# A change to a kernel

A Trainium2 kernel in raw Bass. Each change is traced through the code before it is run; then its result is given, and at the end why.

## The inputs

From the reference program:

~~~python
D_MODEL = 1024
BATCH = 1
SEQ = 128
DEPTH = 2
DEC_BATCH = 1
DEC_SEQ = 256
PAST_LEN = 128
GRID_W = 64
N_MIXERS = 2
N_LAYERS_A = (DEPTH + 1) // 2
N_LAYERS_B = DEPTH // 2
HD_A = 64
H_A = D_MODEL // (2 * HD_A)
H_B = 16
HD_B = D_MODEL // H_B
NA_KH = 8
NA_KW = 16
ROPE_BASE = 10000.0
N_GROUPS = 4
EXP_PER_GROUP = 8
N_EXPERTS = N_GROUPS * EXP_PER_GROUP
TOP_K = 2
D_EXPERT = 512
MOE_BLOCK = 128
Q_BLOCK = 128
LN_EPS = 1e-5
DEEPNORM_ALPHA = (2.0 * DEPTH) ** 0.25
DEEPNORM_BETA = (8.0 * DEPTH) ** -0.25
kernel_name = 'hybrid_diffattn_natten_hmoe_prefix_step'
_drawn_inputs = setup_inputs
def setup_inputs(seed: int = 0) -> dict:
    key = jax.random.key(seed)
    ks = jax.random.split(key, 26)
    f32 = jnp.float32
    D = D_MODEL
    def nrm(k, shape, scale):
        return jax.random.normal(k, shape, f32) * scale
    return {
        'x_prompt': nrm(ks[0], (BATCH, SEQ, D), 1.0),
        'x_sample': nrm(ks[1], (DEC_BATCH, DEC_SEQ, D), 1.0),
        'cache_a_k': nrm(ks[2], (DEC_BATCH, N_LAYERS_A, PAST_LEN, 2 * H_A, HD_A), 1.0),
        'cache_a_v': nrm(ks[3], (DEC_BATCH, N_LAYERS_A, PAST_LEN, H_A, 2 * HD_A), 1.0),
        'cache_b_k': nrm(ks[4], (DEC_BATCH, N_LAYERS_B, PAST_LEN, H_B, HD_B), 1.0),
        'cache_b_v': nrm(ks[5], (DEC_BATCH, N_LAYERS_B, PAST_LEN, H_B, HD_B), 1.0),
        'c': nrm(ks[6], (DEC_BATCH, D), 1.0),
        'c_ctx': nrm(ks[7], (D,), 1.0),
        'w_ada': nrm(ks[8], (DEPTH, D, 6 * D), 0.5 * D ** -0.5),
        'b_ada': nrm(ks[9], (DEPTH, 6 * D), 0.02),
        'ln_g': 1.0 + nrm(ks[10], (DEPTH, 2, D), 0.02),
        'ln_b': nrm(ks[11], (DEPTH, 2, D), 0.02),
        'w_qkv_a': nrm(ks[12], (N_LAYERS_A, D, 3 * D), D ** -0.5),
        'lam_a': nrm(ks[13], (N_LAYERS_A, 4, HD_A), 0.1),
        'subln_a': 1.0 + nrm(ks[14], (N_LAYERS_A, 2 * HD_A), 0.02),
        'w_o_a': nrm(ks[15], (N_LAYERS_A, D, D), DEEPNORM_BETA * D ** -0.5),
        'w_qkv_b': nrm(ks[16], (N_LAYERS_B, D, 3 * D), D ** -0.5),
        'rpb_b': nrm(ks[17], (N_LAYERS_B, H_B, 2 * NA_KH - 1, 2 * NA_KW - 1), 0.02),
        'w_o_b': nrm(ks[18], (N_LAYERS_B, D, D), DEEPNORM_BETA * D ** -0.5),
        'w_rg': nrm(ks[19], (DEPTH, D, N_GROUPS), D ** -0.5),
        'b_rg': nrm(ks[20], (DEPTH, N_GROUPS), 0.01),
        'w_re': nrm(ks[21], (DEPTH, D, N_EXPERTS), D ** -0.5),
        'b_re': nrm(ks[22], (DEPTH, N_EXPERTS), 0.01),
        'w_gate': nrm(ks[23], (DEPTH, N_EXPERTS, D, D_EXPERT), D ** -0.5),
        'w_up': nrm(ks[24], (DEPTH, N_EXPERTS, D, D_EXPERT), D ** -0.5),
        'w_down': nrm(ks[25], (DEPTH, N_EXPERTS, D_EXPERT, D), DEEPNORM_BETA * D_EXPERT ** -0.5),
    }
def setup_inputs(seed=0):
    import zlib
    import numpy as np
    out = dict(_drawn_inputs(seed))
    spreads = {}
    factors = {'cache_b_k': 6.238,
     'cache_b_v': 5.197,
     'lam_a': 8.0,
     'subln_a': 31.501,
     'rpb_b': 200.0,
     'b_rg': 54.463,
     'b_re': 64.0}
    for name, (base, spread) in spreads.items():
        noise = np.random.default_rng([zlib.crc32(name.encode()), seed]).standard_normal(out[name].shape)
        drawn = base * np.exp(spread * noise) if base else spread * noise
        out[name] = jnp.asarray(drawn.astype(out[name].dtype))
    for name, factor in factors.items():
        out[name] = (out[name] * factor).astype(out[name].dtype)
    return out
~~~

## The kernel

This version passes the check below. Parts that the changes do not touch are left out, as marked.

~~~python
from contextlib import ExitStack
import math
import numpy as np
import concourse.bass as bass
from concourse import mybir
P = 128
D = 1024
KD = D // P
NT = 3
LAYERS = 2
HEADS = 16
HD = 64
PAIRS = HEADS // 2
NE = 32
NG = 4
EPG = NE // NG
# ... lines 17 to 22 stand in the diff
W = 2 * FW
WD = D // G
NB = (NT * P * TOPK + NE * (BLK - 1)) // BLK
NBX = NB + 2
# ... lines 27 to 31 left out
GRID_W = 64
NA_KH, NA_KW = 8, 16
ROWS = 256 // GRID_W
BM = 6
BREP = 8
SCALE = HD ** -0.5
ALPHA = (2.0 * LAYERS) ** 0.25
# ... lines 39 to 44 left out
I32 = mybir.dt.int32
# ... lines 46 to 48 left out
NTHR = NT * P // BLK
N_CUM = NE + BUFS
C_ID, C_POS, C_TRI, C_ONE, C_IOTA, C_TOK, C_ROPE, C_WIN, C_BASE, C_LOW, C_THR, C_SPARE, C_SKIP, C_PIECE, C_SEL, C_ZERO = np.cumsum(
    [0, P, P, P, P, P, NT, 2 * 2 * 32, GRID_W, N_CUM, NE, NTHR, 1, 1, 1, P]).tolist()
C_N = C_ZERO + P
# ... lines 54 to 60 stand in the diff
    c[p, C_ID + p] = 1.0
    c[:, C_POS:C_POS + P] = p[None, :] % BLK
    c[:, C_TRI:C_TRI + P] = p[:, None] < p[None, :]
# ... lines 64 to 77 left out
    c[:, C_THR:C_THR + NTHR] = BLK * np.arange(NTHR)[None, :]
    c[:, C_BASE:C_BASE + N_CUM] = np.array(BASE)[np.arange(N_CUM) % BUFS][None, :]
    c[:, C_LOW:C_LOW + NE] = np.arange(NE)[None, :] - 1000.0
    c[:, C_SPARE] = TOPK * NT * P + 1 + p % BLK
    c[:, C_SKIP] = 2.0 * NT * P * (p % BLK)
    c[:, C_PIECE] = p // BLK
    for j in range(G):
        c[j, C_SEL + j * BLK:C_SEL + j * BLK + 2] = 1.0
    return c
def backbone_kernel(nc, x_prompt, x_sample, cache_a_k, cache_a_v, cache_b_k, cache_b_v, c, c_ctx,
# ... lines 88 to 91 left out
    with ctx:
        def sb(name, shape, dt=F32):
            return ctx.enter_context(nc.sbuf_tensor(name, shape, dt))
        def overlay(tensors):
            with ExitStack() as s:
                return [s.enter_context(nc.sbuf_tensor(n, shape, dt)) for n, shape, dt in tensors]
        def sem(name):
            return ctx.enter_context(nc.semaphore(name))
        def sem2(name):
            return [sem(f"{name}_{l}") for l in range(LAYERS)]
        cst = sb("cst", [P, C_ZERO])
        x = sb("x", [P, NT, D])
        modb = sb("modb", [P, 4, D])
        wr = sb("wr", [P, LAYERS, KD, NG + NE])
        br = sb("br", [P, LAYERS, NG + NE])
        condr = sb("condr", [P, 2, KD])
        cond = sb("cond", [P, KD, BLK])
        modT = sb("modT", [P, 2, 2, KD])
        lnc = sb("lnc", [P, 2, KD])
        nmr = sb("nmr", [P, NT])
        lamb = sb("lamb", [P, 4 * HD])
        lam = sb("lam", [P, 4])
        negm = sb("negm", [P, 2, 2])
        sums = sb("sums", [P, 2, 2, PAIRS])
        sqs = sb("sqs", [P, 2, 4])
        hvar = sb("hvar", [P, 4])
        hrs = sb("hrs", [P, 2, 4])
        htmp = sb("htmp", [P, 4])
        hpol = sb("hpol", [P, 4])
        subc = sb("subc", [P, KD])
        rsum = sb("rsum", [P, 2 * HEADS])
        st = sb("st", [P, 2, 6])
        mv = sb("mv", [P, NT, 2])
        var = sb("var", [P, 8])
        newt = sb("newt", [P, 8])
# ... lines 127 to 136 stand in the diff
        sb("raw_region", [P, RING * CH])
        qkv, hT, qT, kT, kctx, vctx, o = overlay([
            ("qkv", [P, NT, 3 * D], F32), ("hT", [P, KD, NT * P], F32), ("qT", [P, KD, NT * P], F32),
            ("kT", [P, KD, 4 * P], F32), ("kctx", [P, D], F32), ("vctx", [P, D], F32), ("o", [P, NT, D], F32)])
        sb("large_region", [P, 2 * RING * CH])
# ... lines 142 to 150 stand in the diff
        prob = [hTf[:, 768 * i:768 * (i + 1)].rearrange("p (h n) -> p h n", h=2) for i in range(2)]
        probT = [hTf[:, 768 * (2 + i):768 * (3 + i)].rearrange("p (h n) -> p h n", h=2) for i in range(2)]
        oT = qT
# ... lines 154 to 157 left out
        ps_t = ctx.enter_context(nc.psum_tensor("ps", [P, 8 * 512], F32))
        ps = ps_t[:, :].rearrange("p (b n) -> p b n", b=8)
        def tile_ps(t):
            return ps_t[:, 1024 * t:1024 * (t + 1)]
        ident = cst[:, C_ID:C_ID + P]
        ones = cst[:, C_ONE:C_ONE + P]
        tri = cst[:, C_TRI:C_TRI + P]
        mdram = nc.dram_tensor("mdram", (LAYERS, 2, 6 * D), F32).ap()
        xmod = nc.dram_tensor("xmod", (NT * P, D), F32).ap()
        ybuf = nc.dram_tensor("ybuf", (TOPK * NT * P + BLK, D), F32).ap()
        bpad = nc.dram_tensor("bpad", (2, HEADS * BM, BREP, P), F32).ap()
        ld_small = sem("ld_small")
        ld_x, ld_wr, cond_zero, lnc_ld = sem("ld_x"), sem("ld_wr"), sem("cond_zero"), sem("lnc_ld")
        st_land = [sem(f"st_land{i}") for i in range(RING)]
        st_free = sem("st_free")
        cond_rdy = sem("cond_rdy")
        mt_ps, mt_rdy, hp_act, hp_dve = sem("mt_ps"), sem("mt_rdy"), sem("hp_act"), sem("hp_dve")
        mbias_ld = sem("mbias_ld")
        mblk_saved = [sem(f"mblk_saved{i}") for i in range(2)]
        mblk_ev = sem("mblk_ev")
        mod_ld, mod_used, lnb_ld = sem("mod_ld"), sem("mod_used"), sem("lnb_ld")
        lam_rdy = sem("lam_rdy")
        pad_done, x2_done = sem("pad_done"), sem("x2_done")
        bias_ld, bias_rdy = sem("bias_ld"), sem("bias_rdy")
        ld_cond = sem("ld_cond")
        out_done = sem("out_done")
        ctx_ld = sem2("ctx_ld")
        h_rdy, hT_ps, hT_rdy = sem2("h_rdy"), sem2("hT_ps"), sem2("hT_rdy")
        qkv_done, qkv_ev = sem2("qkv_done"), sem2("qkv_ev")
        wo_done = sem2("wo_done")
        roped = sem("roped")
        qk_ps, qT_ev, kT_ev = sem2("qk_ps"), sem2("qT_ev"), sem2("kT_ev")
        sc_done, negm_rdy, exp_done, comb_done = sem2("sc_done"), sem2("negm_rdy"), sem2("exp_done"), sem2("comb_done")
# ... lines 191 to 204 stand in the diff
        x_rdy, y_half, nmr_rdy = sem2("x_rdy"), sem2("y_half"), sem("nmr_rdy")
        h_last, y_out = sem("h_last"), sem("y_out")
# ... lines 207 to 234 left out
        def table(eng, col, lo, hi):
            return eng.value_load(tabi[0:1, bass.ds(col, 1)] if not isinstance(col, int) else tabi[0:1, col:col + 1],
                                  min_val=lo, max_val=hi)
        def wait_apart(eng, step, s, value):
            eng.wait_ge(s, value)
            eng.sem_inc(step, 1)
# ... lines 241 to 246 left out
        def _(sp):
            def load_ada(i, k):
                n = ada_chunk(i, k)
                lo = (i % 3) * CH
                sp.wait_ge(st_free, n + 1)
                if k == 0:
                    sp.dma_start(mbias[:, i % 2, :], b_ada[i // 3, lo:lo + CH].rearrange("(j n) -> j n", j=G))\
                        .then_inc(mbias_ld, 16)
                sp.dma_start(raw[:, n % RING, :], w_ada[i // 3].rearrange("(p k) n -> p k n", k=KD)[:, k, lo:lo + CH])\
# ... lines 256 to 258 left out
            for l in range(LAYERS):
                wq = w_qkv[l].rearrange("a (k p) n -> p (a k) n", k=KD)
                for cidx in range(12):
                    n = qkv_chunk(l, cidx)
                    g, ck = cidx // 4, cidx % 4
                    sp.wait_ge(st_free, n + 1)
                    if l and cidx < RING:
                        wait_apart(sp, sp_steps, *taken(0, n % RING, n_all))
                    sp.dma_start(raw[:, n % RING, :].rearrange("p (k n) -> p k n", k=2),
# ... lines 268 to 272 left out
                for c in range(WO_N):
                    n = WO0[l] + c
                    sp.wait_ge(st_free, n + 1)
                    sp.dma_start(raw[:, n % RING, :].rearrange("p (k n) -> p k n", k=2),
# ... lines 277 to 280 left out
                def load(i, e, base, freed):
                    landed = i * 16
                    for s in range(RING):
                        if freed is None:
                            last = MOE0[l] - 1 - (MOE0[l] - 1 - s) % RING if i == 1 else MOE0[l] - 1 - (KD if l == 0 else 0)
                            sp.wait_ge(st_free, RING + last + 1)
                            if i:
                                sp.wait_ge(moe_land[l][s], landed)
                        else:
                            wait_apart(sp, sp_steps, *taken(l, s, freed))
                            sp.wait_ge(moe_land[l][s], landed)
                        dst = ring[:, base + s:base + s + 1, :] if isinstance(base, int) else ring[:, bass.ds(base + s, 1), :]
                        if s < GU:
                            src = (w_gate, w_up)[s % 2][l, bass.ds(e, 1)]
                            src = src.rearrange("a (p k) n -> p (a k) n", k=KD)[:, 4 * (s // 2):4 * (s // 2) + 4, :]
                            dst = dst.rearrange("p a (k n) -> p (a k) n", k=4)
                        else:
                            src = w_down[l, bass.ds(e, 1)]
# ... lines 299 to 315 stand in the diff
                         table(sp, T_CUM - 1 + i, 0, NB))
                landed = n_load * 16
                for s in range(RING):
# ... lines 319 to 325 stand in the diff
                        .then_inc(yg_ld[l][t], 16)
            for t in range(NT):
                sp.wait_ge(x_rdy[1], t + 1)
                dst = y_prompt[0] if t == 0 else y_sample[0, (t - 1) * P:t * P, :]
                sp.dma_start(dst, x[:, t, :]).then_inc(y_out, 16)
            sp.wait_ge(y_out, 16 * NT)
        @block.gpsimd
        def _(pool):
# ... lines 334 to 355 left out
            def chain(ins):
                pool.drain()
                return ins
            for l in range(LAYERS):
# ... lines 360 to 364 left out
                if l == 1:
# ... lines 366 to 369 left out
                    for hf in range(2):
                        for qh in range(BREP):
                            src = bass.AP(tensor=bpad.tensor, offset=hf * HEADS * BM * BREP * P + 63 - 8 * qh,
# ... lines 373 to 384 left out
                def head_norm(q):
                    t, half = q // 2, q % 2
                    s0, ss, r = sums[:, t % 2, 0, 4 * half:4 * half + 4], sqs[:, half, :], hrs[:, half, :]
# ... lines 388 to 394 left out
                    ri = r.bitcast(I32)
                    chain(pool.tensor_scalar(ri, hvar[:, :].bitcast(I32), -0.5, float(0x5F3759DF), ALU.mult, ALU.add))
# ... lines 397 to 406 left out
                    pool.sem_inc(hn_rdy, 1)
# ... lines 408 to 413 left out
                for t in range(NT):
                    pool.wait_ge(xm_rdy[l], t + 1)
                    pool.dma_start(xmod[t * P:(t + 1) * P, :], o[:, t, :]).then_inc(xmod_w[l], 16)
# ... lines 417 to 420 left out
                load_gates(l, 1)
                if l == 1:
# ... lines 423 to 463 stand in the diff
        @block.scalar
        def _(act):
# ... lines 466 to 472 left out
            act.dma_start(cst[:, :], consts[:, 0:C_ZERO]).then_inc(ld_x, 16)
# ... lines 474 to 481 left out
            def take_ada(i):
# ... lines 483 to 487 left out
                act.activation(mst[:, i % 2, :], ps[:, ADA_BANK[i], :], ACT.Copy).then_inc(mblk_ev, 1)
                if i:
                    act.wait_ge(mblk_ev, i + 1)
                    lo = (i % 3) * CH
                    for c in range(2):
                        act.dma_start(mdram[i // 3, c, lo:lo + CH].rearrange("(j n) -> j n", j=G), mst[c:P:BLK, i % 2, :])\
                            .then_inc(mblk_saved[i % 2], 16)
                if i == 3:
                    for r, w in enumerate((ln_g, ln_b)):
                        act.dma_start(mst[2 + r:2 * BLK:BLK, 1, :], w[0, 1].rearrange("(j n) -> j n", j=2)).then_inc(lnc_ld, 16)
# ... lines 498 to 508 left out
            for l in range(LAYERS):
                for w, lo, hi in ((w_rg, 0, NG), (w_re, NG, NG + NE)):
                    rows = w[l].rearrange("(j r h b) n -> b r j h n", j=G, h=2, b=G)
                    for b in range(G):
                        for j in range(G):
                            load_wr(wr[b * BLK:(b + 1) * BLK, l, 2 * j:2 * j + 2, lo:hi], rows[b, :, j])
# ... lines 515 to 517 left out
            act.activation(lam[:, 2:4], lam[:, 0:2], ACT.Exp).then_inc(lam_rdy, 1)
# ... lines 519 to 523 left out
            for l in range(LAYERS):
# ... lines 525 to 543 left out
                def exps(u):
# ... lines 545 to 550 left out
                    for h in range(2):
                        ins = act.activation(e[:, h, 0:n], ps[:, 2 * (u % 2) + h, 0:n], ACT.Exp,
# ... lines 553 to 579 left out
                for h in range(2):
                    act.wait_ge(xT_ps[l], NT + h)
                    act.activation(qT[:, 4 * h:4 * h + 4, 2 * P:3 * P], ps[:, 4 + h, :].rearrange("p (k n) -> p k n", k=4),
# ... lines 583 to 592 stand in the diff
                    act.activation(sg[:, :], ps[:, 1, 0:FW], ACT.Silu).then_inc(sg_rdy[l], 1)
                    act.wait_ge(ht_done[l], b + 1)
                    act.activation(hm[:, :, :], ps[:, 3, 0:P].rearrange("p (j n) -> p j n", j=G), ACT.Copy)\
                        .then_inc(hm_rdy[l], 1)
                body(0)
                with act.Fori(1, n_blk) as b:
                    body(b)
                act.wait_ge(dn_used[l], n_blk * 2 + 2)
                act.sem_inc(hm_rdy[l], BUFS - 1)
# ... lines 602 to 610 left out
        def _(pe):
            mm = nc.tensor.matmul
            pe.sem_inc(st_free, RING)
            for l in range(LAYERS):
                pe.sem_inc(gu_used[l], 2)
                pe.sem_inc(dn_used[l], 2)
            pe.wait_ge(cond_rdy, 1)
            def ada_wave(i, k):
                if k == 2:
                    pe.wait_ge(mbias_ld, 16 * (i + 1))
                if k == KD - 1:
                    for j in range(G):
                        mm(ps[j * BLK:(j + 1) * BLK, ADA_BANK[i], :], cst[0:G, C_SEL + j * BLK:C_SEL + (j + 1) * BLK],
                           mbias[:, i % 2, :], start=False, stop=False)
                n = ada_chunk(i, k)
                wait_chunk(pe, n)
                for j in range(G):
                    ins = mm(ps[j * BLK:(j + 1) * BLK, ADA_BANK[i], :], cond[:, k, :],
# ... lines 629 to 658 left out
            def turn_mod(i, bank):
                for kk in range(4):
                    ins = nc.tensor.transpose(ps[:, bank, kk * P:(kk + 1) * P], mst[:, i, kk * P:(kk + 1) * P], ident)
# ... lines 662 to 664 left out
            for l in range(LAYERS):
# ... lines 666 to 714 left out
                def scores(u):
# ... lines 716 to 723 left out
                    if biased:
                        m0 = (2 - 2 * (t - 1)) * GRID_W
                        for h in range(2):
                            at = (2 * j + h) * BM * GRID_W + m0
# ... lines 728 to 802 left out
                def logits(t):
                    pe.wait_ge(xT_rdy[l], t + 1)
                    for k in range(KD):
                        if t == NT - 1 and k == KD // 2:
                            pe.wait_ge(xT_rdy[l], NT + 1)
                        ins = mm(ps[:, 6 if t else 7, t * w36:(t + 1) * w36], qT[:, k, t * P:(t + 1) * P], wr[:, l, k, :],
                                 start=(k == 0), stop=(k == KD - 1))
                    return ins
                wo_tile(0)
                wo_tile(1)
                turn_x(0)
                wo_tile(2)
# ... lines 815 to 821 stand in the diff
                        for a in range(lo, hi):
                            ada_wave(5, a)
                waves(0, 2)
                turn_x(2)
                logits(2).then_inc(rt_pe[l], 1)
                waves(2, 6)
                pe.wait_ge(rt_dve[l], 1)
                a_all = rt[:, 384:480].rearrange("p (t e) -> p t e", t=NT)
# ... lines 830 to 839 stand in the diff
                           start=(i == 0), stop=(i == t))
                waves(6, 7)
                pe.wait_ge(rt_dve[l], 3)
                mm(ps[0:NE, 4, 0:2], rt[0:NE, 1440:1440 + NE], rt[0:NE, 600:602], start=True, stop=True)
                mm(ps[:, 4, 2:3], ones[0:NE, :], rt[0:NE, 601:602], start=True, stop=True)
                mm(ps[:, 3, 0:NE], rt[0:NE, 640:768], rt[0:NE, 1440:1440 + NE], start=True, stop=True).then_inc(rt_pe[l], 1)
                waves(7, 8)
                pe.wait_ge(rt_dve[l], 4)
                mm(ps[0:1, 2, T_LIST:T_LIST + NE], cst[0:NE, C_TOK:C_TOK + 1], rt[0:NE, 800:832], start=True, stop=True)
                mm(ps[0:1, 2, T_CUM:T_CUM + N_CUM], rt[0:NE, 600:601], rt[0:NE, 2304:2304 + N_CUM], start=True, stop=True)
                mm(ps[0:1, 2, T_NBLK:T_NBLK + 1], rt[0:NE, 600:601], ones[0:NE, 0:1], start=True, stop=True)\
                    .then_inc(rt_pe[l], 1)
                if l == 0:
                    pe.wait_ge(mblk_ev, 6)
                for i in range(2 * NT):
                    pe.wait_ge(rt_dve[l], 5 + i)
# ... lines 856 to 863 stand in the diff
                    for half in range(2):
                        for s in (2 * half, 2 * half + 1):
                            pe.wait_ge(moe_land[l][s], landed)
                        w = ring[:, slot + 2 * half:slot + 2 * half + 2, :]
                        for kk in range(4):
                            k = 4 * half + kk
                            for j in range(G):
                                at = kk * DE + j * FW
                                ins = mm(ps[j * BLK:(j + 1) * BLK, 1, 0:W].rearrange("p (a n) -> p a n", a=2), xs[:, k, :],
                                         w[:, :, at:at + FW], start=(k == 0), stop=(k == KD - 1))
                        ins.then_inc(gu_used[l], 1)
                def transpose_h(b):
                    pe.wait_ge(hp_rdy[l], b + 1)
                    nc.tensor.transpose(ps[:, 3, 0:P], hp[:, :], ident).then_inc(ht_done[l], 1)
                def down(b, slot, landed):
                    pe.wait_ge(hm_rdy[l], b + 1)
                    pe.wait_ge(yo_rdy[l], b + 1)
                    for c in range(2):
                        pe.wait_ge(moe_land[l][GU + c], landed)
                        for q in range(2):
                            for j in range(G):
                                ins = mm(ps[j * BLK:(j + 1) * BLK, 5, 0:WD], hm[:, 2 * c + q, :],
                                         ring[:, slot + GU + c, q * D + j * WD:q * D + (j + 1) * WD],
                                         start=(c + q == 0), stop=(c + q == 2))
                        ins.then_inc(dn_used[l], 1)
                with pe.Fori(0, n_trip) as trip:
                    for turn in range(BUFS):
                        at = trip * BUFS + turn
                        landed = at * 16 + 16
                        first = table(pe, T_CUM + 1 + at, 0, NB)
                        end = table(pe, T_CUM + 2 + at, 1, NB + BUFS - 1)
                        with pe.Fori(first, end) as b:
                            gate_up(b, BASE[turn], landed)
                            transpose_h(b)
                            down(b, BASE[turn], landed)
        @block.vector
        def _(dve):
            v = nc.vector
            def chain(ins):
                dve.drain()
                return ins
            v.memset(cond[:, :, :], 0.0).then_inc(cond_zero, 1)
            for l in range(LAYERS):
                dve.sem_inc(yo_rdy[l], 1)
# ... lines 908 to 912 left out
            def take_h(t, k):
                c = min(t, 1)
                v.tensor_scalar(hT[:, k, t * P:(t + 1) * P], tile_ps(t)[:, k * P:(k + 1) * P], modT[:, 1, c, k:k + 1],
# ... lines 916 to 922 stand in the diff
            dve.wait_ge(ld_small, 16 * (1 + P // 16))
            lv = lamb[:, :].rearrange("p (a b d) -> p a b d", a=2, b=2)
# ... lines 925 to 930 left out
            def rsqrt(r, a, tmp, pol):
                chain(v.tensor_scalar(r.bitcast(I32), a.bitcast(I32), -0.5, float(0x5F3759DF), ALU.mult, ALU.add))
# ... lines 933 to 947 left out
            def layer_norm_rows(l):
                dve.wait_ge(lnb_ld, 64 * (2 * l + 1))
                for t in range(NT):
# ... lines 951 to 965 left out
                    v.tensor_tensor(o[:, t, :].rearrange("p (j b r) -> p j r b", j=G, b=KD),
                                    t1[:, :].rearrange("p (j r b) -> p j r b", j=G, b=KD),
                                    modb[:, sc + 1, :].rearrange("p (j r b) -> p j r b", j=G, b=KD),
# ... lines 969 to 972 left out
                dve.sem_inc(mod_used, 1)
# ... lines 974 to 996 left out
            for l in range(LAYERS):
# ... lines 998 to 1045 left out
                def take_o(q):
                    t, half = q // 2, q % 2
# ... lines 1048 to 1059 left out
                    dve.sem_inc(o_ev[l], 1)
                    if half:
                        dve.sem_inc(o_rdy[l], 1)
# ... lines 1063 to 1115 left out
                rx = col(64, 15).rearrange("p (t n) -> p t n", t=NT)
                iota = cst[:, C_IOTA:C_IOTA + P]
                def b3(a, n):
                    return a.unsqueeze(2).to_broadcast([P, NT, n])
                def iota3(n):
                    return iota[:, 0:n].unsqueeze(1).to_broadcast([P, NT, n])
                def first_max(vals, n, mx, one):
                    tmp = col(288, NT * n).rearrange("p (t n) -> p t n", t=NT)
                    low = cst[:, C_LOW:C_LOW + n].unsqueeze(1).to_broadcast([P, NT, n])
# ... lines 1125 to 1132 left out
                def one_row(a, n):
                    return rt[0:1, a:a + n]
                def first_of(vals, n, best, at):
                    tmp = one_row(1300, n)
                    chain(v.tensor_reduce(best, vals, AX, ALU.max))
                    chain(v.tensor_scalar(tmp, vals, best, -1000.0, ALU.is_equal, ALU.mult))
# ... lines 1139 to 1145 stand in the diff
                chain(v.tensor_scalar(one_row(1336, NG), iota[0:1, 0:NG], one_row(1291, 1), BIG, ALU.is_equal, ALU.mult))
                chain(v.scalar_tensor_tensor(seen.rearrange("p (g n) -> p g n", g=NG),
                                             one_row(1336, NG).unsqueeze(2).to_broadcast([1, NG, EPG]), -BIG,
                                             lg[0:1, 0, NG:].rearrange("p (g n) -> p g n", g=NG), ALU.add, ALU.add))
                first_of(seen, NE, best, picked[:, 0:1])
# ... lines 1151 to 1157 stand in the diff
                oneg = col(32, NT * NG).rearrange("p (t n) -> p t n", t=NT)
                first_max(gl, NG, col(0, NT), oneg)
                pen = col(48, NT * NG).rearrange("p (t n) -> p t n", t=NT)
# ... lines 1161 to 1165 left out
                first_max(el, NE, col(6, NT), e2)
                v.tensor_tensor(a_all, e1, e2, ALU.add).then_inc(rt_dve[l], 1)
# ... lines 1168 to 1174 stand in the diff
                cnt = rt[0:NE, 590:591]
                chain(v.tensor_copy(cnt, ps[0:NE, 5, 0:1]))
                chain(v.tensor_scalar(rt[0:NE, 608:608 + NTHR], cst[0:NE, C_THR:C_THR + NTHR], cnt, None, ALU.is_lt))
# ... lines 1178 to 1184 stand in the diff
                dve.wait_ge(rt_pe[l], 3)
                first_b, ordn, used = rt[0:NE, 604:605], rt[0:NE, 605:606], rt[0:NE, 601:602]
                chain(v.tensor_copy(rt[0:NE, 604:606], ps[0:NE, 4, 0:2]))
                v.tensor_scalar(rt[0:NE, 800:832], iota[0:NE, 0:NE], ordn, used, ALU.is_equal, ALU.mult)
                dve.wait_ge(x2_done, l + 1)
                v.tensor_scalar(rt[0:NE, 2304:2304 + N_CUM], iota[0:NE, 0:N_CUM], ordn, 1.0, ALU.subtract, ALU.is_gt)
                dve.drain()
                dve.sem_inc(rt_dve[l], 1)
                sp_ = col(928, 96).rearrange("p (t e) -> p t e", t=NT)
                chain(v.tensor_copy(sp_, ps[:, 7, 0:96].rearrange("p (t e) -> p t e", t=NT)))
                chain(v.tensor_scalar(col(768, NE), ps[:, 3, 0:NE], float(BLK), None, ALU.mult))
# ... lines 1196 to 1200 left out
                si = rt[:, 2000:2000 + 12].bitcast(I32)
                v.tensor_single_scalar(si[:, 0:6], sloti[:, :], BLK.bit_length() - 1, op=ALU.arith_shift_right)
                chain(v.tensor_single_scalar(si[:, 6:12], sloti[:, :], BLK - 1, op=ALU.bitwise_and))
# ... lines 1204 to 1206 left out
                for k in range(TOPK):
                    v.tensor_scalar(rowf.rearrange("p (t k) -> p t k", k=TOPK)[:, :, k], cst[:, C_TOK:C_TOK + NT],
                                    1.0 + k * NT * P, None, ALU.add)
                dve.drain()
                for i in range(2 * NT):
# ... lines 1212 to 1218 stand in the diff
                v.tensor_scalar(empty, val, 0.0, None, ALU.is_lt)
                chain(v.tensor_scalar(half, val, float(NT * P), -float(NT * P), ALU.is_ge, ALU.mult))
# ... lines 1221 to 1229 stand in the diff
                chain(v.tensor_scalar(di, ps[0:1, 4, 2:3], BUFS - 1.0, 43.0, ALU.add, ALU.mult))
                v.tensor_scalar(more, count, 1.0, None, ALU.add)
                chain(v.tensor_single_scalar(di, di, 7, op=ALU.arith_shift_right))
                chain(v.tensor_copy(trips, di))
                chain(v.scalar_tensor_tensor(spare, trips, float(BUFS), count, ALU.mult, ALU.subtract))
                chain(v.tensor_scalar(one_row(1500, N_CUM), iota[0:1, 0:N_CUM], more, 0.0, ALU.subtract, ALU.max))
                chain(v.tensor_scalar(one_row(1500, N_CUM), one_row(1500, N_CUM), spare, None, ALU.min))
                v.tensor_copy(tabi[:, T_TRIP:T_NLD], trips)
                v.tensor_scalar(tabi[:, T_NLD:T_NALL], count, BUFS + 1.0, None, ALU.max)
                dve.wait_ge(rt_pe[l], 4)
                v.tensor_copy(tabi[:, 0:T_CUM], ps[0:1, 2, 0:T_CUM])
# ... lines 1241 to 1278 stand in the diff
                dve.sem_inc(yo_rdy[l], BUFS - 2)
                take_experts(l, 0)
                take_experts(l, 1)
                spread(l, 0, 2)
                if l == 0:
# ... lines 1284 to 1293 left out
                    for t in range(NT):
                        scale_rows(t, modb)
                        dve.sem_inc(x_rdy[l], 1)
# ... lines 1297 to 1327 left out
~~~

## The check

Each version is built for the chip and then run in the instruction-level simulator with its race detector on. The run must end, and the outputs must be finite and agree with the reference within bounds. A version can fail by a data race, a semaphore race, a deadlock, NaN or inf, wrong values, a read of memory that it has not written, or a refusal by the build. The simulator fills memory that was never written with NaN and refuses most reads of bytes that still belong to an earlier tile.

## Change 1, to the kernel above

~~~diff
--- before.py
+++ after.py
@@ -17,6 +17,7 @@
 DE = 512
 TOPK = 2
 BUFS = 3
+LANES = 3
 G = 4
 BLK = P // G
 FW = DE // G
@@ -54,7 +55,8 @@
 T_LIST, T_CUM = 0, NE
 T_NBLK = T_CUM + N_CUM
 T_TRIP, T_NLD, T_NALL, T_PRE, T_BASE = (T_NBLK + i for i in (1, 2, 3, 4, 6))
-T_N = T_BASE + N_CUM
+T_TRIO, T_PAIR = T_BASE + N_CUM, T_BASE + N_CUM + 1
+T_N = T_PAIR + 1
 def constants():
     c = np.zeros((P, C_N), np.float32)
     p = np.arange(P)
@@ -127,10 +129,10 @@
         rstd = sb("rstd", [P, 8])
         gatew = sb("gatew", [P, 2, NT])
         sloti = sb("sloti", [P, 2 * NT], I32)
-        rowi = sb("rowi", [P, NBX], I32)
-        idy = sb("idy", [P, 1], I32)
-        toki = sb("toki", [P, NBX], I32)
-        idx = sb("idx", [P, 1], I32)
+        rowi = sb("rowi", [P, NBX + 8], I32)
+        idy = sb("idy", [P, LANES], I32)
+        toki = sb("toki", [P, NBX + 8], I32)
+        idx = sb("idx", [P, LANES], I32)
         tabi = sb("tabi", [1, T_N], I32)
         (ring,) = overlay([("ring", [P, BUFS * RING, CH], F32)])
         raw = ring[:, 0:RING, :]
@@ -142,9 +144,9 @@
         rope, t1 = overlay([("rope", [P, 4, 512], F32), ("t1", [P, D], F32)])
         (btab,) = overlay([("btab", [P, HEADS * BM * GRID_W], F32)])
         yo, xs, xg, sg, hp, hm, _, mst, mbias = overlay([
-            ("yo", [P, WD], F32), ("xs", [P, KD, BLK], F32), ("xg", [P, WD], F32),
+            ("yo", [P, LANES, WD], F32), ("xs", [P, KD, BLK], F32), ("xg", [P, LANES, WD], F32),
             ("sg", [P, FW], F32), ("hp", [P, FW], F32), ("hm", [P, G, BLK], F32),
-            ("small_gap", [P, 3136 - (WD + KD * BLK + WD + 3 * FW)], F32), ("mst", [P, 2, 512], F32),
+            ("small_gap", [P, 3136 - (2 * LANES * WD + KD * BLK + 3 * FW)], F32), ("mst", [P, 2, 512], F32),
             ("mbias", [G, 2, 512], F32)])
         sb("small_region", [P, 6144])
         hTf = hT[:, :, :].rearrange("p k n -> p (k n)")
@@ -191,14 +193,16 @@
         pT_done, pT_ev, pv_done, o_ev, o_rdy = sem2("pT_done"), sem2("pT_ev"), sem2("pv_done"), sem2("o_ev"), sem2("o_rdy")
         oT_ps, oT_rdy = sem2("oT_ps"), sem2("oT_rdy")
         xm_rdy, xmod_w, xT_ps, xT_rdy = sem2("xm_rdy"), sem2("xmod_w"), sem2("xT_ps"), sem2("xT_rdy")
-        rt_pe, rt_dve, rt_act = sem2("rt_pe"), sem2("rt_dve"), sem2("rt_act")
-        tab_rdy, tok_rdy, rt_free = sem2("tab_rdy"), sem2("tok_rdy"), sem2("rt_free")
-        lg_rdy, sel_rdy, key_rdy, key_ps = sem2("lg_rdy"), sem2("sel_rdy"), sem2("key_rdy"), sem2("key_ps")
+        rt_pe, rt_dve, rt_act = sem2("rt_pe"), sem2("rt_dve"), sem("rt_act")
+        tab_rdy, tok_rdy, rt_free = sem("tab_rdy"), sem("tok_rdy"), sem("rt_free")
+        lg_rdy, sel_rdy, key_rdy, key_ps = sem("lg_rdy"), sem("sel_rdy"), sem("key_rdy"), sem("key_ps")
         moe_land = [[sem(f"moe_land{l}_{i}") for i in range(RING)] for l in range(LAYERS)]
         gu_used, dn_used = sem2("gu_used"), sem2("dn_used")
-        idx_rdy, idy_rdy, gath = sem2("idx_rdy"), sem2("idy_rdy"), sem2("gath")
+        idx_rdy, idy_rdy = sem2("idx_rdy"), sem2("idy_rdy")
+        gath = [[sem(f"gath{l}_{i}") for i in range(LANES)] for l in range(LAYERS)]
+        y_wr = [[sem(f"y_wr{l}_{i}") for i in range(LANES)] for l in range(LAYERS)]
         xs_rdy, hp_rdy, ht_done, sg_rdy, hm_rdy = sem2("xs_rdy"), sem2("hp_rdy"), sem2("ht_done"), sem2("sg_rdy"), sem2("hm_rdy")
-        yo_rdy, y_wr = sem2("yo_rdy"), sem2("y_wr")
+        yo_rdy = sem2("yo_rdy")
         pool_steps, sp_steps = sem("pool_steps"), sem("sp_steps")
         sq_done, sq_rdy, hn_rdy = sem("sq_done"), sem("sq_rdy"), sem("hn_rdy")
         yg_ld = [[sem(f"yg_ld{l}_{t}") for t in range(NT)] for l in range(LAYERS)]
@@ -299,17 +303,17 @@
                             src = src.rearrange("a (c m p) n -> p (a c) m n", c=2, m=2)[:, s - GU, :, :]
                             dst = dst.rearrange("p a (m n) -> p (a m) n", m=2)
                         sp.dma_start(dst, src).then_inc(moe_land[l][s], 16)
-                sp.wait_ge(sel_rdy[l], 1)
+                sp.wait_ge(sel_rdy, l + 1)
                 picks = [table(sp, T_PRE + i, 0, NE - 1) for i in range(2)]
                 sp.wait_ge(out_done, 32 * (l + 1))
                 for i in range(2):
                     load(i, picks[i], BASE[i], None)
-                sp.wait_ge(tab_rdy[l], 1)
+                sp.wait_ge(tab_rdy, l + 1)
                 n_load = table(sp, T_NLD, BUFS + 1, NE)
                 n_blk = table(sp, T_NBLK, 24, NB)
                 n_all = table(sp, T_NALL, 24, NB + BUFS - 1)
                 sp.wait_ge(xmod_w[l], 16 * NT)
-                sp.wait_ge(rt_free[l], 1)
+                sp.wait_ge(rt_free, l + 1)
                 load(2, table(sp, T_LIST + 2, 0, NE - 1), BASE[2], None)
                 with sp.Fori(BUFS, n_load) as i:
                     load(i, table(sp, T_LIST + i, 0, NE - 1), table(sp, T_BASE + i, 0, 2 * RING),
@@ -319,7 +323,10 @@
                     wait_apart(sp, sp_steps, moe_land[l][s], landed)
                 for s in range(RING):
                     sp.sem_inc(moe_land[l][s], 16 * (BUFS - 1))
-                wait_apart(sp, sp_steps, y_wr[l], n_blk * 16)
+                trios = table(sp, T_TRIO, 2, 3)
+                pairs = table(sp, T_PAIR, 8, NB // 2)
+                for lane in range(LANES):
+                    wait_apart(sp, sp_steps, y_wr[l][lane], (trios + pairs if lane < 2 else trios) * 16)
                 for t in range(NT):
                     sp.dma_start(ypair[:, 2 * t:2 * t + 2, :],
                                  ybuf[0:2 * NT * P, :].rearrange("(s t p) d -> p t s d", s=TOPK, p=P)[:, t])\
@@ -423,41 +430,53 @@
                     load_affine(l, 1)
                 pool.wait_ge(xmod_w[l], 16 * NT)
                 pool.wait_ge(out_done, 32 * (l + 1))
-                pool.wait_ge(tok_rdy[l], 1)
-                def gather(b):
+                pool.wait_ge(tok_rdy, l + 1)
+                def gather(b, lane):
                     later = not isinstance(b, int)
-                    pool.tensor_copy(idx[:, :], toki[:, bass.ds(b, 1)] if later else toki[:, b:b + 1])\
-                        .then_inc(idx_rdy[l], 1)
+                    at = idx[:, lane:lane + 1]
+                    pool.tensor_copy(at, toki[:, bass.ds(b, 1)] if later else toki[:, b:b + 1]).then_inc(idx_rdy[l], 1)
                     wait_apart(pool, pool_steps, idx_rdy[l], b + 1)
-                    pool.indirect_dma_start(out=xg[:, :], out_offset=None, in_=xmod.rearrange("r (j w) -> (r j) w", j=G),
-                                            in_offset=bass.IndirectOffsetOnAxis(ap=idx[:, 0:1], axis=0),
+                    pool.indirect_dma_start(out=xg[:, lane, :], out_offset=None,
+                                            in_=xmod.rearrange("r (j w) -> (r j) w", j=G),
+                                            in_offset=bass.IndirectOffsetOnAxis(ap=at, axis=0),
                                             bounds_check=G * NT * P - 1, oob_is_err=False)\
-                        .then_inc(gath[l], 16)
-                def store(b):
+                        .then_inc(gath[l][lane], 16)
+                def store(b, lane):
                     wait_apart(pool, pool_steps, yo_rdy[l], b + 2)
-                    pool.tensor_copy(idy[:, :], rowi[:, bass.ds(b, 1)] if not isinstance(b, int) else rowi[:, b:b + 1])\
+                    at = idy[:, lane:lane + 1]
+                    pool.tensor_copy(at, rowi[:, bass.ds(b, 1)] if not isinstance(b, int) else rowi[:, b:b + 1])\
                         .then_inc(idy_rdy[l], 1)
                     wait_apart(pool, pool_steps, idy_rdy[l], b + 1)
                     pool.indirect_dma_start(out=ybuf.rearrange("r (j w) -> (r j) w", j=G),
-                                            out_offset=bass.IndirectOffsetOnAxis(ap=idy[:, 0:1], axis=0),
-                                            in_=yo[:, :], in_offset=None,
-                                            bounds_check=G * (TOPK * NT * P + 1) - 1, oob_is_err=False).then_inc(y_wr[l], 16)
-                def next_gather(b):
-                    pool.wait_ge(xs_rdy[l], b + 1)
-                    gather(b + 1)
-                gather(0)
-                pool.wait_ge(tab_rdy[l], 1)
+                                            out_offset=bass.IndirectOffsetOnAxis(ap=at, axis=0),
+                                            in_=yo[:, lane, :], in_offset=None,
+                                            bounds_check=G * (TOPK * NT * P + 1) - 1, oob_is_err=False)\
+                        .then_inc(y_wr[l][lane], 16)
+                def body(b, lane, after_next):
+                    wait_apart(pool, pool_steps, xs_rdy[l], b + 1)
+                    gather(b + 2, after_next)
+                    store(b, lane)
+                gather(0, 0)
+                gather(1, 1)
+                pool.wait_ge(tab_rdy, l + 1)
                 n_blk = table(pool, T_NBLK, 24, NB)
-                next_gather(0)
-                next_gather(1)
-                store(0)
-                with pool.Fori(1, n_blk) as b:
-                    next_gather(b + 1)
-                    store(b)
+                for lane in range(LANES):
+                    body(lane, lane, (2, 0, 1)[lane])
+                pool.wait_ge(rt_free, l + 1)
+                trios = table(pool, T_TRIO, 2, 3)
+                pairs = table(pool, T_PAIR, 8, NB // 2)
+                with pool.Fori(1, trios) as i:
+                    for lane in range(LANES):
+                        body(3 * i + lane, lane, (2, 0, 1)[lane])
+                with pool.Fori(0, pairs) as i:
+                    for lane in range(2):
+                        body(3 * trios + 2 * i + lane, lane, lane)
                 if l == 0:
                     load_affine(l, 1)
-                wait_apart(pool, pool_steps, gath[l], n_blk * 16 + 32)
-                wait_apart(pool, pool_steps, y_wr[l], n_blk * 16)
+                for lane in range(LANES):
+                    wait_apart(pool, pool_steps, gath[l][lane], (trios + pairs) * 16 + 16 if lane < 2 else trios * 16)
+                for lane in range(LANES):
+                    wait_apart(pool, pool_steps, y_wr[l][lane], (trios + pairs if lane < 2 else trios) * 16)
                 if l == 0:
                     pool.wait_ge(x_rdy[0], NT)
             pool.wait_ge(out_done, 16 * 4)
@@ -583,10 +602,10 @@
                                    ACT.Copy).then_inc(xT_rdy[l], 1)
                 rx = rt[:, 64:64 + 15]
                 act.wait_ge(rt_dve[l], 2)
-                act.activation(rx, rx, ACT.Exp).then_inc(rt_act[l], 1)
+                act.activation(rx, rx, ACT.Exp).then_inc(rt_act, 1)
                 if l == 0:
                     take_ada(5)
-                act.wait_ge(tab_rdy[l], 1)
+                act.wait_ge(tab_rdy, l + 1)
                 n_blk = table(act, T_NBLK, 24, NB)
                 def body(b):
                     act.wait_ge(gu_used[l], read_up(b))
@@ -815,7 +834,7 @@
                 if l == 0:
                     pe.wait_ge(ld_wr, 16 * LAYERS * (2 * G * G + 2))
                 turn_x(1)
-                logits(0).then_inc(lg_rdy[l], 1)
+                logits(0).then_inc(lg_rdy, 1)
                 logits(1)
                 def waves(lo, hi):
                     if l == 0:
@@ -830,10 +849,10 @@
                 for t in range(NT):
                     ins = mm(ps[0:NE, 5, 0:1], a_all[:, t, :], ones[:, 0:1], start=(t == 0), stop=(t == NT - 1))
                 ins.then_inc(rt_pe[l], 1)
-                pe.wait_ge(key_rdy[l], 1)
+                pe.wait_ge(key_rdy, l + 1)
                 mm(ps[0:NE, 3, P:P + NE], ones[0:1, 0:NE], rt[0:1, 1400:1400 + NE], start=True, stop=True)
                 mm(ps[0:NE, 3, P + NE:P + NE + 1], rt[0:1, 1400:1400 + NE], ones[0:1, 0:1], start=True, stop=True)\
-                    .then_inc(key_ps[l], 1)
+                    .then_inc(key_ps, 1)
                 for t in range(NT):
                     for i in range(t + 1):
                         mm(ps[:, 7, t * NE:(t + 1) * NE], tri if i == t else ones, a_all[:, i, :],
@@ -856,8 +875,8 @@
                     ins = mm(ps[:, 1, 0:NBX], rt[:, 2400 + i * P:2400 + (i + 1) * P],
                              rt[:, 3200 + i * NBX:3200 + (i + 1) * NBX], start=(i == 0), stop=(i == 2 * NT - 1))
                 ins.then_inc(rt_pe[l], 1)
-                pe.wait_ge(tab_rdy[l], 1)
-                pe.wait_ge(tok_rdy[l], 1)
+                pe.wait_ge(tab_rdy, l + 1)
+                pe.wait_ge(tok_rdy, l + 1)
                 n_trip = table(pe, T_TRIP, 1, (NE + BUFS) // BUFS)
                 def gate_up(b, slot, landed):
                     pe.wait_ge(xs_rdy[l], b + 1)
@@ -916,7 +935,7 @@
                                 modT[:, 0, c, k:k + 1], ALU.mult, ALU.add).then_inc(hp_dve, 1)
             dve.wait_ge(mt_ps, 1)
             take_mod(7)
-            v.tensor_copy(tabi[:, T_BASE:T_N], cst[0:1, C_BASE:C_BASE + N_CUM])
+            v.tensor_copy(tabi[:, T_BASE:T_TRIO], cst[0:1, C_BASE:C_BASE + N_CUM])
             dve.sem_inc(mt_rdy, 1)
             for k in range(KD):
                 take_h(0, k)
@@ -1139,7 +1158,7 @@
                     chain(v.scalar_tensor_tensor(tmp, tmp, 1000.0, iota[0:1, 0:n], ALU.add, ALU.add))
                     chain(v.tensor_reduce(at, tmp, AX, ALU.min))
                 best, picked, seen = one_row(1290, 1), one_row(1292, 2), one_row(1340, NE)
-                dve.wait_ge(lg_rdy[l], 1)
+                dve.wait_ge(lg_rdy, l + 1)
                 dve.wait_ge(ld_wr, 16 * LAYERS * (2 * G * G + 2))
                 chain(v.tensor_tensor(lg[:, 0], ps[:, 7, 0:36], br[:, l, :], ALU.add))
                 first_of(lg[0:1, 0, 0:NG], NG, best, one_row(1291, 1))
@@ -1151,7 +1170,7 @@
                 chain(v.tensor_scalar(one_row(1400, NE), iota[0:1, 0:NE], picked[:, 0:1], -2 * BIG, ALU.is_equal, ALU.mult))
                 chain(v.tensor_tensor(seen, seen, one_row(1400, NE), ALU.add))
                 first_of(seen, NE, best, picked[:, 1:2])
-                v.tensor_copy(tabi[:, T_PRE:T_BASE], picked).then_inc(sel_rdy[l], 1)
+                v.tensor_copy(tabi[:, T_PRE:T_BASE], picked).then_inc(sel_rdy, 1)
                 dve.wait_ge(rt_pe[l], 1)
                 chain(v.tensor_tensor(lg[:, 1:], ps[:, 6, 36:NT * 36].rearrange("p (t n) -> p t n", t=NT - 1),
                                       br[:, l, :].unsqueeze(1).to_broadcast([P, NT - 1, 36]), ALU.add))
@@ -1168,7 +1187,7 @@
                 v.tensor_scalar(one_row(1400, NE), iota[0:1, 0:NE], picked[:, 0:1], -200.0, ALU.is_equal, ALU.mult)
                 chain(v.tensor_scalar(seen, iota[0:1, 0:NE], picked[:, 1:2], -100.0, ALU.is_equal, ALU.mult))
                 chain(v.tensor_tensor(one_row(1400, NE), one_row(1400, NE), seen, ALU.add))
-                v.tensor_tensor(one_row(1400, NE), one_row(1400, NE), iota[0:1, 0:NE], ALU.add).then_inc(key_rdy[l], 1)
+                v.tensor_tensor(one_row(1400, NE), one_row(1400, NE), iota[0:1, 0:NE], ALU.add).then_inc(key_rdy, 1)
                 v.tensor_tensor(rx[:, :, 0:NG], gl, b3(col(0, NT), NG), ALU.subtract)
                 v.tensor_tensor(rx[:, :, NG], col(6, NT), col(3, NT), ALU.subtract).then_inc(rt_dve[l], 1)
                 dve.wait_ge(rt_pe[l], 2)
@@ -1178,7 +1197,7 @@
                 chain(v.tensor_reduce(rt[0:NE, 600:601], rt[0:NE, 608:608 + NTHR], AX, ALU.add))
                 v.tensor_copy(rt[0:NE, 601:602], rt[0:NE, 608:609])
                 v.tensor_scalar(rt[0:NE, 640:768], cst[0:NE, C_ONE:C_ONE + P], rt[0:NE, 600:601], None, ALU.mult)
-                dve.wait_ge(key_ps[l], 1)
+                dve.wait_ge(key_ps, l + 1)
                 chain(v.tensor_copy(rt[0:NE, 1436:1437], ps[0:NE, 3, P + NE:P + NE + 1]))
                 chain(v.tensor_scalar(rt[0:NE, 1440:1440 + NE], ps[0:NE, 3, P:P + NE], rt[0:NE, 1436:1437], None, ALU.is_gt))
                 dve.sem_inc(rt_dve[l], 1)
@@ -1212,7 +1231,7 @@
                     v.tensor_scalar(col(2400 + i * P, P), cst[:, C_POS:C_POS + P], sf[:, 6 + i:7 + i], None, ALU.is_equal)
                     v.tensor_scalar(col(3200 + i * NBX, NBX), iota[:, 0:NBX], sf[:, i:i + 1],
                                     rowf[:, i:i + 1], ALU.is_equal, ALU.mult).then_inc(rt_dve[l], 1)
-                chain(v.memset(xg[:, :], 0.0))
+                chain(v.memset(xg[:, :, :], 0.0))
                 dve.wait_ge(rt_pe[l], 5)
                 val, empty, half, tok = (rt[:, 3600 + i * NBX:3600 + (i + 1) * NBX] for i in range(4))
                 chain(v.tensor_scalar(val, ps[:, 1, 0:NBX], -1.0, None, ALU.add))
@@ -1221,9 +1240,9 @@
                 chain(v.tensor_tensor(tok, val, half, ALU.add))
                 chain(v.scalar_tensor_tensor(tok, empty, cst[:, C_SKIP:C_SKIP + 1], tok, ALU.mult, ALU.add))
                 chain(v.tensor_scalar(tok, tok, 0.0, float(G), ALU.max, ALU.mult))
-                v.tensor_scalar(toki[:, :], tok, cst[:, C_PIECE:C_PIECE + 1], None, ALU.add).then_inc(tok_rdy[l], 1)
+                v.tensor_scalar(toki[:, 0:NBX], tok, cst[:, C_PIECE:C_PIECE + 1], None, ALU.add).then_inc(tok_rdy, 1)
                 chain(v.scalar_tensor_tensor(half, empty, cst[:, C_SPARE:C_SPARE + 1], val, ALU.mult, ALU.add))
-                v.tensor_scalar(rowi[:, :], half, float(G), cst[:, C_PIECE:C_PIECE + 1], ALU.mult, ALU.add)
+                v.tensor_scalar(rowi[:, 0:NBX], half, float(G), cst[:, C_PIECE:C_PIECE + 1], ALU.mult, ALU.add)
                 count, trips, spare, more = (one_row(a, 1) for a in (2045, 2046, 2047, 2048))
                 di = one_row(2044, 1).bitcast(I32)
                 v.tensor_copy(count, ps[0:1, 4, 2:3])
@@ -1241,38 +1260,51 @@
                 v.tensor_tensor(tabi[:, T_CUM:T_NBLK], ps[0:1, 2, T_CUM:T_NBLK], one_row(1500, N_CUM), ALU.add)
                 v.tensor_copy(tabi[:, T_NBLK:T_TRIP], ps[0:1, 2, T_NBLK:T_TRIP])
                 chain(v.tensor_scalar(tabi[:, T_NALL:T_PRE], ps[0:1, 2, T_NBLK:T_TRIP], spare, None, ALU.add))
-                dve.sem_inc(tab_rdy[l], 1)
-                dve.wait_ge(rt_act[l], 1)
+                dve.sem_inc(tab_rdy, 1)
+                nblk, trio, duo = (tabi[:, a:a + 1] for a in (T_NBLK, T_TRIO, T_PAIR))
+                chain(v.tensor_single_scalar(trio, nblk, 1, op=ALU.bitwise_and))
+                chain(v.scalar_tensor_tensor(duo, trio, -3.0, nblk, ALU.mult, ALU.add))
+                v.tensor_scalar(trio, trio, 2.0, None, ALU.add)
+                chain(v.tensor_scalar(duo, duo, -6.0, None, ALU.add))
+                chain(v.tensor_single_scalar(duo, duo, 1, op=ALU.arith_shift_right))
+                dve.wait_ge(rt_act, l + 1)
                 chain(v.tensor_reduce(col(9, NT), rx[:, :, 0:NG], AX, ALU.add))
                 chain(v.tensor_scalar(col(12, NT), rx[:, :, NG], 1.0, None, ALU.add))
                 chain(v.tensor_tensor(col(9, NT), col(9, NT), col(12, NT), ALU.mult))
                 chain(v.reciprocal(gatew[:, 0, :], col(9, NT)))
                 chain(v.tensor_tensor(gatew[:, 1, :], gatew[:, 0, :], rx[:, :, NG], ALU.mult))
-                dve.sem_inc(rt_free[l], 1)
-                dve.wait_ge(tab_rdy[l], 1)
+                dve.sem_inc(rt_free, 1)
+                dve.wait_ge(tab_rdy, l + 1)
                 n_blk = table(dve, T_NBLK, 24, NB)
-                def take_x(b):
-                    later = not isinstance(b, int)
-                    dve.wait_ge(gath[l], b * 16 + 16)
-                    if not (not later and b == 0):
+                def take_x(b, lane, turn):
+                    dve.wait_ge(gath[l][lane], turn * 16 + 16)
+                    if not (isinstance(b, int) and b == 0):
                         dve.wait_ge(gu_used[l], b * 2 + 2)
-                    v.transpose(xs[:, :, :].rearrange("p k n -> p (k n)"), xg[:, :]).then_inc(xs_rdy[l], 1)
+                    v.transpose(xs[:, :, :].rearrange("p k n -> p (k n)"), xg[:, lane, :]).then_inc(xs_rdy[l], 1)
                 def hidden(b):
                     dve.wait_ge(sg_rdy[l], b + 1)
                     v.tensor_tensor(hp[:, :], sg[:, :], ps[:, 1, FW:W], ALU.mult).then_inc(hp_rdy[l], 1)
-                def take_y(b):
+                def take_y(b, lane, turn):
                     dve.wait_ge(dn_used[l], b * 2 + 4)
-                    if not (isinstance(b, int) and b == 0):
-                        dve.wait_ge(y_wr[l], b * 16)
-                    v.tensor_copy(yo[:, :], ps[:, 5, 0:WD]).then_inc(yo_rdy[l], 1)
-                def body(b):
+                    if not (isinstance(turn, int) and turn == 0):
+                        dve.wait_ge(y_wr[l][lane], turn * 16)
+                    v.tensor_copy(yo[:, lane, :], ps[:, 5, 0:WD]).then_inc(yo_rdy[l], 1)
+                def body(b, lane, lanes, turn):
                     hidden(b)
-                    take_x(b + 1)
-                    take_y(b)
-                take_x(0)
-                body(0)
-                with dve.Fori(1, n_blk) as b:
-                    body(b)
+                    take_x(b + 1, (lane + 1) % lanes, turn + (lane + 1) // lanes)
+                    take_y(b, lane, turn)
+                take_x(0, 0, 0)
+                for lane in range(LANES):
+                    body(lane, lane, LANES, 0)
+                dve.wait_ge(rt_free, l + 1)
+                trios = table(dve, T_TRIO, 2, 3)
+                pairs = table(dve, T_PAIR, 8, NB // 2)
+                with dve.Fori(1, trios) as i:
+                    for lane in range(LANES):
+                        body(3 * i + lane, lane, LANES, i)
+                with dve.Fori(0, pairs) as i:
+                    for lane in range(2):
+                        body(3 * trios + 2 * i + lane, lane, 2, trios + i)
                 dve.drain()
                 dve.sem_inc(xs_rdy[l], BUFS - 2)
                 dve.sem_inc(hp_rdy[l], BUFS - 1)
~~~

### Trace

1. Hunks in order.
- `LANES = 3`; `T_TRIO`, `T_PAIR` appended to the table.
- `rowi`, `toki` 8 columns wider; `idx`, `idy` 3 columns.
- `yo`, `xg` get 3 lanes of `WD`; `small_gap` shrinks.
- Eight per-layer semaphore pairs become single ones; `gath` and `y_wr` become 2x3.
- SP waits use `l + 1`; its `y_wr` wait becomes one per lane.
- Pool loop: two gathers ahead, three peeled bodies, a trio loop, a pair loop.
- ACT and PE: renamed waits and increments.
- DVE: `tabi` init range, wider `xg` memset, `toki`/`rowi` slices, trio/pair arithmetic, lane-indexed `take_x`/`take_y`, the same loop split.

2. Semaphore count. Eight pairs become singles: minus 8. `gath` goes 2 to 6 and `y_wr` 2 to 6: plus 8. Net zero, so the semaphore limit is no nearer after this change.

3. Space. RING = 6 and CH = 2048 follow from 4 GU + 2 slots and from `(i % 3) * CH` over 6D. The ring is 147456 bytes, the small region 24576, `cst` 4180, `x` 12288, `modb` 16384, `wr` 2304, `br` 288, `condr` to `lamb` 2316, `lam` to `newt` 568: 210360. The rest was 32+24+24+228+228+4+4+432 = 976, giving 211336. Growth is 64 (`rowi`, `toki`) + 16 + 8 = 88, giving 211424 of about 212992. Some 1.5 KB remains for padding.

4. Overlay. WD = 256. `yo` 0..768, `xs` 768..1024, `xg` 1024..1792, `sg` 1792..1920, `hp` 1920..2048, `hm` 2048..2176. The gap is 3136 - (1536 + 256 + 384) = 960, so `mst` stays at 3136. Does the move meet a new neighbour? `t1` is at 2048..3072, so `hm` now shares bytes with `t1[0:128]`. In the printed lines DVE uses `t1` in `layer_norm_rows`, before routing; ACT writes `hm` only after the `hp_rdy`, `ht_done` chain that begins on DVE. Afterwards PE's last `hm` read raises `dn_used`, which the last `take_y` waits for at `b * 2 + 4`. Any later DVE `t1` write is behind that.

5. The same region holds `btab` for layer 1. Could a trailing gather or store of layer 0 land on it? Pool waits every `gath` lane and every `y_wr` lane, then `x_rdy[0]`, before its layer 1 code. The PE's `btab` reads precede routing in layer 1, and DVE's memset follows `rt_pe`. Ordered.

6. Table values. `trio = nblk & 1`, `duo = nblk - 3*trio`, then trio + 2, duo - 6, shift by one. nblk 24: T = 2, pairs 9, 6 + 18 = 24. nblk 25: T = 3, pairs 8, 9 + 16 = 25. nblk 55 (NB): T = 3, pairs 23. All are within `table(…, 2, 3)` and `8, NB // 2 = 27`. The unchained `trio + 2` touches other bytes than the following `duo - 6`, whose drain covers both. The last shift is chained before `sem_inc(rt_free, 1)`, and SP, Pool and DVE all wait on `rt_free` before loading these words. The bitwise op on int32 matches the existing `bitwise_and` use. The init now copies `T_BASE:T_TRIO`, 35 columns, equal to `N_CUM`.

7. Could layer 1 overwrite `T_TRIO` while SP reads it in layer 0? SP loads it before the `yg_ld` DMAs. DVE's layer 1 comes after the experts are taken from those loads; the exact wait is left out, but the same loads carried SP's earlier table reads too.

8. Merged semaphores. Could a wait for 1 in layer 0 see layer 1's increment? ACT, PE and Pool pass their waits on `tab_rdy`, `tok_rdy` and `rt_free` before finishing layer 0's blocks, on which DVE's loop depends. SP passes `sel_rdy` before its first loads and `rt_free` before the later ones. Each name has one incrementing engine. No ambiguity.

9. Pool, first trips. `gather(0,0)`, `gather(1,1)`. Body 0: `xs_rdy` 1, gather 2 into lane 2, store 0. Body 1: `xs_rdy` 2, gather 3 into lane 0, freed by block 0's transpose. Body 2: gather 4 into lane 1. Trio i repeats (2, 0, 1). Block 3T lies in lane 0 and 3T+1 in lane 1 when the pair loop starts. There body b waits `xs_rdy` b+1 and refills the lane just read. Last trips gather n_blk into lane 0 and n_blk+1 into lane 1. Totals: lanes 0 and 1 have T+P+1, lane 2 has T, matching the final waits.

10. DVE turns. `take_x(1,1,0)`, `take_x(2,2,0)`, `take_x(3,0,1)` waits `gath[0]` at 32, its second gather. The last trio calls turn T on lane 0 for block 3T, the (T+1)th on that lane. Pair lane 0 calls lane 1 at turn T+i, pair lane 1 calls lane 0 at T+i+1. The last is `take_x(n_blk, 0, T+P)`, met by T+P+1 gathers. Each lane has one gather in flight, so the partial increments of a DMA cannot fill another's count, the hazard the Trainium skill's DMA page describes.

11. Is there a cycle? DVE's `take_x(b+1)` needs a gather issued in Pool body b-1, which follows store b-1 and needs `yo_rdy` b+1 from `take_y(b-1)`, earlier on DVE. `take_y(b)` waits for the earlier store in the same lane, block b-3 or b-2 (at the switch, 3T waits on 3T-3). `down(b)` waits `yo_rdy` b+1, met by the initial one plus b. No cycle.

12. Index columns. `idx` lane reuse follows the `xs_rdy` of a gather that DVE had waited for. `idy` lane reuse follows `yo_rdy` b+2, after `take_y` waited for that lane's `y_wr`. The register bound of `toki` is 3*3 + 2*26 + 1 + 2 = 64 under width 65; real values reach 56, under NBX = 57, the written part.

13. Stores now overlap: formerly `y_wr` at `b * 16` serialised them. Can two write the same `ybuf` bytes? Real rows are distinct token/slot pairs. An empty position gives row 768 + p % 32, and `bounds_check` keeps only rows up to 768, so p % 32 = 0 alone could write. Position 0 is filled in every block below n_blk, and only those are stored. No byte is shared by the actual indices. A checker that took the whole of `ybuf` would object; nothing printed shows that.

14. `xg` stale rows: the memset covers all three lanes before `tok_rdy`, so skipped rows hold finite values. Those columns produce only rows that are not stored.

15. Weighing: counts, lanes, bounds and overlay close. The riskiest new access is the overlapping indirect store to `ybuf`, closed by distinct rows and the `G * (TOPK * NT * P + 1) - 1` bound. The forecast is a pass.

Verdict before the run: it passes the check (chance of passing: 77 in 100).

### Result

The version failed with a data race.

~~~text
RaceCondition: Single-core race (core 0)
WRITE(t1) without proper synchronization with prior op READ(hm) which is PE instruction #2650, but this WRITE is only synchronized with PE instructions through #2564.
Prior Instruction I-3678 :  PE Matmult out=[dt.float32@ps_set+395776:[[4096, 32], [1, 256]]] in=[dt.float32@ring_set+33536:[[36864, 128], [1, 256]], dt.float32@hm_set:[[128, 128], [1, 32]]] start_tensor_calc=True stop_tensor_calc=False tile_size=(128, 32) tile_position=(0, 96) 
Current Instruction I-5713 : DVE TensorTensor wait:S[lnb_ld]>=96 out=[dt.float32@t1_set:[[1024, 128], [1, 1024]]] in=[dt.float32@qkv_set+6144:[[9216, 128], [1, 1024]], dt.float32@modb_set:[[4096, 128], [1, 1024]]] op=AluOpType.mult 
~~~

## Trying a fix

PE #2650, a `down` matmul reading `hm`, is not ordered before DVE's write of `t1`, synchronized only through PE #2564. Three lanes of `yo` and `xg` (`("xg", [P, LANES, WD], F32)`) push `hm` from columns 1024..1152 to 2048..2176, onto `t1`'s 2048..3072. The last `take_y` covers only the `n_blk` real blocks. PE runs through `T_CUM`, padded by `spare` blocks, which still read `xs`, `hp` and `hm`; ring offset 33536 is 16*2048 + 768, slot `BASE[2] + GU`. One block is 49 PE instructions, so #2565 to #2662 fits two padding blocks. A repair must keep padding reads off `t1`. `sg` is not read there, and its last reader is DVE itself; swapping places adds no wait, unlike waiting for `n_all`.

~~~diff
--- before.py
+++ after.py
@@ -144,7 +144,7 @@
         rope, t1 = overlay([("rope", [P, 4, 512], F32), ("t1", [P, D], F32)])
         (btab,) = overlay([("btab", [P, HEADS * BM * GRID_W], F32)])
-        yo, xs, xg, sg, hp, hm, _, mst, mbias = overlay([
+        yo, xs, xg, hp, hm, sg, _, mst, mbias = overlay([
             ("yo", [P, LANES, WD], F32), ("xs", [P, KD, BLK], F32), ("xg", [P, LANES, WD], F32),
-            ("sg", [P, FW], F32), ("hp", [P, FW], F32), ("hm", [P, G, BLK], F32),
+            ("hp", [P, FW], F32), ("hm", [P, G, BLK], F32), ("sg", [P, FW], F32),
             ("small_gap", [P, 3136 - (2 * LANES * WD + KD * BLK + 3 * FW)], F32), ("mst", [P, 2, 512], F32),
             ("mbias", [G, 2, 512], F32)])
~~~

`hp` and `hm` end at column 2048, so every tile that a padding block reads lies below `t1`. Only `sg` shares its bytes; ACT's last write there precedes `sg_rdy` and DVE's last `hidden`, and `dve.drain()` after the loops stands between that and the later `t1` write on the same engine. Sizes, the gap of 960 and `mst` at 3136 stay. The remaining risk is a left-out use of `rope` or `btab`, or a fault in the lane loops that this race hid. A pass is likely. Chance of passing: 80 in 100.

The patched version passed the check.

The pass confirms that keeping `hp` and `hm` below `t1` cures the race without an added wait; it was not run on a chip. Nothing of the change is given up. "A repair must keep padding reads off `t1`" is too strong: ordering them before the write would do. "Only `sg` shares its bytes" overlooks `small_gap` and `btab`.

## Why change 1 failed

The message gives the rule: a write needs an order after every earlier read of its bytes, reads of unused results included. Before the change `hm` lay under `rope`, clear of `t1`. On a chip the write could land before the read and corrupt it, but phantom output in bank 5 is never taken by `take_y` and the next printed group there opens with `start`, so likely only the checker objects (not run).

The trace in hindsight. Step 4 found the right overlap and closed it wrongly: "PE's last `hm` read raises `dn_used`, which the last `take_y` waits for at `b * 2 + 4`." That assumed PE and DVE run the same number of blocks. Printed lines deny it: `end = table(pe, T_CUM + 2 + at, 1, NB + BUFS - 1)`, and `dve.sem_inc(hp_rdy[l], BUFS - 1)` and `act.sem_inc(hm_rdy[l], BUFS - 1)`, which release blocks that DVE never consumes. Step 4's "Any later DVE `t1` write is behind that" is therefore false. Step 5 asked about trailing accesses but only for Pool's DMAs, not for the `down` reads of padding blocks. Step 15 repeated that "overlay" closes. Step 11 is wrong that the gather for `take_x(b+1)` "follows store b-1": `body` issues `gather(b + 2, after_next)` before `store(b, lane)`, so that gather follows store b-2 only. This is a weaker need, and it makes no cycle. The counts in steps 2, 3, 6, 9, 10 and 12 hold.

To carry over. When an overlay change moves a buffer onto another's bytes, compare the reader's total trip count, padding blocks included, with the last semaphore value the new writer waits for.
